# A change to a kernel

A Trainium2 kernel in raw Bass. Each change is traced through the code before it is run; then its result is given, and at the end why.

## The inputs

From the reference program:

~~~python
D_MODEL = 1024
BATCH = 1
SEQ = 256
DEPTH = 4
N_MIXERS = 3
HEAD_DIM = 64
N_HEADS = 12
MIX_WIDTH = N_HEADS * HEAD_DIM
N_MEM = 256
N_MEM_HEADS = 4
MEM_WIDTH = N_MEM_HEADS * HEAD_DIM
ROPE_DIM = HEAD_DIM // 4
ROPE_THETA = 500000.0
POS_OFFSET_RANGE = 8192
IDX_HEADS = 8
IDX_DIM = 64
TOPK_MAX = 256
QBLOCK_A = 64
DIL_PAIRS = ((128, 1), (512, 4), (2048, 16))
B_GROUP_HEADS = 4
B_V_DIM = MIX_WIDTH // B_GROUP_HEADS
MOBA_BLOCK = 256
MOBA_TOPK = 3
QBLOCK_C = 16
D_FF = -(-8 * D_MODEL // (3 * 256)) * 256
ALPHA = (2 * DEPTH) ** 0.25
BETA = (8 * DEPTH) ** -0.25
LN_EPS = 1e-5
WIDTH_A = 3 * MIX_WIDTH + IDX_HEADS * IDX_DIM + IDX_HEADS + IDX_DIM + MEM_WIDTH
WIDTH_BC = 3 * MIX_WIDTH + MEM_WIDTH
DEPTH_2 = 2
CHUNK = 64
D_MIX = D_MODEL
D_RET = D_MIX // 2
D_SB = D_MIX - D_RET
RET_HEADS = 4
RET_HEAD_DIM = D_RET // RET_HEADS
SB_HEADS = 8
SB_HEAD_DIM = D_SB // SB_HEADS
Q_BLOCK = 128
ROPE_BASE = 10000.0
EPS = 1e-6
ADA_SCALE = 0.2
D_IN = sum(SPLIT_SIZES)
def setup_inputs(seed=0):
    out = dict(first_inputs(seed))
    for name, value in second_inputs(seed + 1).items():
        if name != "x":
            out[name + "_2"] = value
    return out
def setup_inputs(seed=0):
    import zlib
    import numpy as np
    out = dict(_drawn_inputs(seed))
    spreads = {}
    factors = {'mem_ln_g': 8.0,
     'mem_ln_b': 8.0,
     'idx_kn_g': 8.0,
     'idx_kn_b': 8.0,
     'norm_g_2': 8.0,
     'b_ada_2': 3.584,
     'final_g_2': 2.796}
    for name, (base, spread) in spreads.items():
        noise = np.random.default_rng([zlib.crc32(name.encode()), seed]).standard_normal(out[name].shape)
        drawn = base * np.exp(spread * noise) if base else spread * noise
        out[name] = __import__('jax').numpy.asarray(drawn.astype(out[name].dtype))
    for name, factor in factors.items():
        out[name] = (out[name] * factor).astype(out[name].dtype)
    return out
~~~

## The kernel

This version passes the check below. Parts that the changes do not touch are left out, as marked.

~~~python
from collections import namedtuple
from contextlib import ExitStack
import numpy as np
import concourse.bass as bass
from concourse import mybir
F32 = mybir.dt.float32
F32R = mybir.dt.float32r
BF16 = mybir.dt.bfloat16
I32 = mybir.dt.int32
ALU = mybir.AluOpType
ACT = mybir.ActivationFunctionType
AX = mybir.AxisListType
P = 128
D = 1024
SEQ = 256
RB = SEQ // P
KC = D // P
KINDS = "ABCA"
LAST = len(KINDS) - 1
HD = 64
NH = 12
MIX = NH * HD
MEM_H = 4
MEMW = MEM_H * HD
IDX_H = 8
IDX_W = IDX_H * HD
# ... lines 27 to 29 left out
DIL = 3
DIL_H = 4
DIL_V = MIX // DIL_H
D_FF = 2816
FF_STEP = 256
FF_STEPS = D_FF // FF_STEP
# ... lines 36 to 39 left out
RET_H, RET_D = 4, 128
SB_H, SB_D = 8, 64
EPS_2 = 1e-6
ROPE_BASE = 10000.0
TW = 2048
BLK = 512
RAW = 3
# ... lines 47 to 53 stand in the diff
    def __init__(self, sem):
        self.sem, self.count, self.value = sem, 0, {}
    def hit(self, key=None, by=1):
        self.count += by
        if key is not None:
            self.value[key] = self.count
        return self.sem
    def at(self, key):
        return self.sem, self.value.get(key, -1)
    def now(self):
        return self.sem, self.count
class Ring:
    def __init__(self, sems, places):
        self.sems, self.places, self.uses = sems, places, 0
    def take(self):
        self.uses += 1
        return self.uses - 1
    def place(self, use):
        return self.places[use % len(self.places)]
    def sem(self, use):
        return self.sems[use % len(self.places)]
    def free(self, use):
        return self.sem(use), use // len(self.places)
    def out(self, use):
        return self.sem(use), use // len(self.places) + 1
# ... lines 79 to 81 left out
    def wait_ge(self, sem, value):
        assert value >= 0
        if self.seen.get(sem.num, 0) < value:
            self.e.wait_ge(sem, value)
            self.seen[sem.num] = value
# ... lines 87 to 93 left out
    def wait_ge(self, sem, value):
        pass
# ... lines 96 to 108 left out
class Plan:
    def __init__(self, gemm, wide, tr):
        self.gemms, self.wide, self.tr = gemm, wide, tr
        self.steps, self.tiles, self.ending = [], [], []
        self.owed, self.given_back, self.rounded, self.used, self.oldest = RING, 0, 0, {}, 0
        self.last, self.xt_uses, self.xt_last, self.before, self.gens = {}, {}, {}, {}, []
        self.blocks, self.ring_of, self.turns, self.units, self.unit_of = {}, {}, {}, {}, []
# ... lines 116 to 120 left out
    def add(self, what, job=None):
        self.steps.append((what, job))
# ... lines 123 to 126 left out
        for _ in range(self.rounded):
            self.add("low")
        self.rounded = 0
    def split(self):
        self.low()
        if self.owed:
            self.owed -= 1
            self.high()
        self.owed, self.given_back = self.owed + self.given_back, 0
    def tile(self, *what):
        self.tiles.append(Tile(*what))
        return len(self.tiles) - 1
    def xt(self, gen, rb, groups=(0, 1)):
        if gen not in self.gens and gen[0] != "mem":
# ... lines 141 to 146 left out
    def gemm(self, t, rb, half, gen, ring, use, kind="block", prompt=False, part=None):
        if part == 0:
            self.add("gemm", Gemm(t, rb, half, gen, ring, use, kind, part))
            return
        for r in range(RB) if kind in BOTH else (rb,):
            self.xt_last[gen, r] = t, rb
        self.last[t] = rb
        self.add("gemm", Gemm(t, rb, half, gen, ring, use, kind, part))
        self.used[t] = self.used.get(t, 0) + 1
        while self.used.get(self.oldest) == RB or self.oldest < t and self.tiles[self.oldest].name == "w_ada_2":
            back = self.tiles[self.oldest].name != "w_ada_2"
            self.given_back, self.owed = self.given_back + (back and not prompt), self.owed + (back and prompt)
            self.oldest += 1
    def step_background(self):
        if self.background and next(self.background[0], self) is self:
            self.background.pop(0)
    def beside(self, *generators):
        self.background[:] = [self.abreast(*self.background, *generators)]
# ... lines 165 to 167 left out
    def on(self):
        self.step_background()
        self.split()
# ... lines 171 to 174 left out
    def block(self, name, layer, cols, gen, then, what="half", late=None):
        uses = [self.gemms.take() for _ in range(RB)]
        for half in range(2):
# ... lines 178 to 189 left out
        uses = [self.gemms.take() for _ in range(2)]
        for half in range(2):
            t = self.tile(name, layer, cols, "half", 4 * half)
# ... lines 193 to 197 left out
    def group(self, blocks, gen, after, prompt=False, more=None):
        t = [[self.tile(name, layer, cols, what, 4 * half) for name, layer, cols, what, _ in blocks]
             for half in range(2)]
        t_more = self.tile(*more[:4], 0) if more else None
        uses_more = []
        for rb in range(RB):
# ... lines 204 to 218 left out
        for rb in range(RB):
# ... lines 220 to 222 left out
    def evacuate(self, where, silu=False, by=("act", "dve")):
        def then(rb, use, tile, ring="gemm"):
            self.blocks[where, rb] = use
            self.ring_of[where] = ring
            self.add("evac", Evac(where, rb, use, tile, silu, by[rb], ring))
        return then
    def turn(self, what, layer, rb, chunks, by):
        use = self.tr.take()
# ... lines 231 to 245 left out
        left = list(generators)
# ... lines 247 to 259 left out
    def memory_norm(self):
        for rb in range(RB):
            self.add("mem_stats", rb)
            self.add("gain", ("mem", rb))
            yield
            self.add("bias", ("mem", rb))
            yield
# ... lines 267 to 286 stand in the diff
                self.xt(("mem",), rb, (g,))
            self.on()
        return then
    def ada_tile(self):
        layer, c, half = self.ada_left.pop(0)
# ... lines 292 to 303 left out
        for rb in range(RB):
            self.add("ki_stats", (layer, rb))
        for rb in range(RB):
            self.add("rope", ("qi", layer, rb))
        yield
        for rb in range(RB):
            self.add("ki_norm", (layer, rb))
        yield
        for rb in range(RB):
            self.turn("qi", layer, rb, range(4), "act")
        yield
        for rb in range(RB):
            self.turn("ki", layer, rb, range(1), "act")
        yield
        for rb in range(RB):
# ... lines 319 to 328 left out
    def turn_heads(self, layer, what, rb, steps=1):
        self.add("rope", (what, layer, rb))
        for _ in range(steps):
# ... lines 332 to 335 left out
        for rb in range(RB):
# ... lines 337 to 340 left out
        pieces = nk // P * (1 if kind == "dil" else len(heads))
# ... lines 342 to 368 left out
        gen, out = ("ff", layer), ("ln2", layer)
# ... lines 370 to 373 left out
                self.add("gate", Ff(layer, step, rb, use, tile))
# ... lines 375 to 378 left out
        def down(step, t, rb, prompt=False, part=None):
# ... lines 380 to 410 left out
        for rb in range(RB):
# ... lines 412 to 453 left out
    def first_layer(self, layer):
        kind, gen, a, mix = KINDS[layer], ("in", layer), KINDS[:layer].count("A"), ("mix", layer)
        w_in = {"A": "w_in_a", "B": "w_in_b", "C": "w_in_c"}[kind]
        at = a if kind == "A" else 0
# ... lines 458 to 462 left out
        def proj(c):
            by = ("act", "act" if kind == "A" and c < 3 else "dve")
# ... lines 465 to 467 left out
        qi = (w_in, at, 3 * MIX, "half", self.evacuate(("qi", layer)))
        def queries(rb):
            def then():
# ... lines 471 to 486 stand in the diff
                uses_more.append(self.wide.take())
                for half in range(2):
                    self.gemm(halves[half], rb, half, gen, "gemm", use, prompt=True)
# ... lines 490 to 498 stand in the diff
                    self.beside(self.indexer_work(layer))
                self.on()
                self.gemm(t_more, rb, 0, gen, "wide", uses_more[rb], prompt=True)
                self.on()
            self.second_half(more, gen, uses_more)
        if layer == 0:
            self.block(w_in, at, 3 * MIX, gen, qi[-1])
            project(0)
            self.add("rope_tables")
            self.add("small")
# ... lines 509 to 515 stand in the diff
            first_columns(proj(0))
            project(1)
        else:
# ... lines 519 to 522 left out
        self.out_and_forward(layer)
    def attention(self, layer, gen, keys, values, tail):
        kind, mix = KINDS[layer], ("mix", layer)
# ... lines 526 to 532 stand in the diff
            self.beside(units)
            self.step_background()
        def keys_turned(rb):
            def then():
                self.beside(self.turn_heads(layer, "k", rb, 2 if kind == "A" and rb == 0 else 1))
                self.step_background() if late else self.on()
# ... lines 539 to 568 stand in the diff
        mix = ("mix", layer)
        key = ("ln1", layer)
        def sums(h):
            def then(rb, use, tile):
                job = Residual(key, rb, h, tile, "gemm", use, True)
# ... lines 574 to 644 left out
        units = [self.stick_breaking(layer, n) for n in range(SB_H // 2)]
# ... lines 646 to 649 left out
    def headed(self, units, steps):
        if steps:
            next(units[0])
            units[0] = self.begun(units[0])
        for _ in range(steps):
            yield
        yield from self.pipelined(units)
# ... lines 657 to 661 left out
        gen, mix = ("sin", layer), ("sout", layer)
# ... lines 663 to 687 left out
        first = [rotations(0), rows] if layer == 0 else [rows_rotations, self.on]
# ... lines 689 to 691 left out
        self.beside(self.pipelined([self.retention(layer, h) for h in range(RET_H)]))
        for c, what in ((4, "sq"), (5, "sk")):
# ... lines 694 to 717 left out
                late.append(Gated(layer, rb, h, tile, "gemm", use))
# ... lines 719 to 757 left out
        for layer in range(len(KINDS)):
            self.first_layer(layer)
        for layer in range(DEPTH_2):
# ... lines 761 to 765 left out
        self.place = {t: g for g, t in enumerate(self.places)}
        steps, highs, lows, done = [], iter(self.places), iter(self.places), 0
        for what, job in self.steps:
# ... lines 769 to 781 left out
def products(e, dst, a_hi, a_lo, b_hi, b_lo, first, last):
    e.matmul(dst, a_hi, b_hi, start=first, stop=False)
    e.matmul(dst, a_hi, b_lo, start=False, stop=False)
    return e.matmul(dst, a_lo, b_hi, start=False, stop=last)
# ... lines 786 to 794 left out
def accumulate(e, pieces, work, nk):
    banks = [pieces[n][0] for n, *_ in work]
    for i, (n, left, right, cols) in enumerate(work):
        dst = pieces[n][1] if cols is None else pieces[n][1][:, nk - cols:nk]
        m = e.matmul(dst, left, right, start=banks[i] not in banks[:i], stop=banks[i] not in banks[i + 1:])
    return m
def unit_keys(j):
# ... lines 802 to 811 stand in the diff
        if part in (6, 7):
            for use in plan.turns["rq" if part == 6 else "rk", layer]:
                engine.wait_ge(*K.turned.at(use))
        elif part == 3:
            engine.wait_ge(*K.turned.at(plan.rets[layer, RET_H - 1].out))
    if where == ("tail", 2):
        engine.wait_ge(*K.mods_stored[0].at(0))
    if where[0] == "sq" and where[1] == 0:
        engine.wait_ge(*K.multiplied.at((plan.down_tile[LAST, FF_STEPS - 1], 1)))
def tensor_program(pe, K):
    e, plan, psum = pe.e, K.plan, K.psum
    def xt(j):
        stage, rb, g = j.gen[0], j.rb, j.g
# ... lines 825 to 829 left out
        elif stage in ("in", "ff"):
# ... lines 831 to 850 left out
        for _ in range(count):
            e.matmul(psum[:, K.wide.place(0), :], K.zeros[:, 0:P], K.zeros[:, :], start=True, stop=True)
    def gemm(j):
        s, rb = plan.place[j.tile] % RING, j.rb
        hi, lo = K.w_hi[:, s, :], K.w_lo[:, s, :]
        pe.wait_ge(*K.halved(j.tile))
        if j.kind == "down":
            first, last = j.half == 0, j.half == FF_STEPS - 1
            if first:
                pe.wait_ge(*K.wide.free(j.use))
            pe.wait_ge(*K.tr.out(plan.ff_turn[j.gen[1], j.half]))
            parts = (0, 1) if j.part is None else (j.part,)
            for h, c in ((h, c) for h in range(2) for c in parts):
                left = [v[:, c, rb * P:rb * P + P] for v in (K.ht_hi[j.half % 4], K.ht_lo[j.half % 4])]
                w = c * D + h * BLK
                m = products(e, psum[:, K.wide.place(j.use) + h, :], left[0], left[1], hi[:, w:w + BLK],
# ... lines 867 to 899 stand in the diff
        rb, layer = j.rb, j.layer
        pe.wait_ge(*K.tr.free(j.use))
        if j.what in ("q", "k", "qi"):
# ... lines 903 to 911 left out
    def dots(j):
        nk = (j.rb + 1) * P
        for what in ("qi", "ki"):
# ... lines 915 to 921 left out
    def scores(j):
        rb, nk = j.rb, unit_keys(j)
        for use in plan.turns["q", j.layer] + plan.turns["k", j.layer]:
            pe.wait_ge(*K.tr.out(use))
        pe.wait_ge(*K.wide.free(j.wide))
        pe.wait_ge(*K.ld_masks.at(0))
# ... lines 928 to 936 stand in the diff
            h = j.heads[0]
            work = [(g, head_cols(K.qt, g * DIL_H + h, rb * P, P), head_cols(K.kt, g * DIL_H + h, 0, nk), None)
# ... lines 939 to 949 left out
    def turn_prob(j):
        nk, slot = unit_keys(j), j.prob % 2
        pieces = [(n, kb) for n in range(1 if j.kind == "dil" else len(j.heads)) for kb in range(nk // P)]
        for g, use in enumerate(j.turns):
# ... lines 954 to 962 left out
    def weigh(j):
        nk, slot, to = unit_keys(j), j.prob % 2, K.tr.place(j.out)
        pe.wait_ge(*K.tr.free(j.out))
        for use in j.turns:
            pe.wait_ge(*K.tr.out(use))
        for n, h in enumerate(j.heads):
            for kb in range(nk // P):
                if j.kind == "mem":
                    c0, w, rows = MEMW + h * HD, HD, K.kv
                else:
                    w, rows = DIL_V if j.kind == "dil" else HD, K.proj
                    c0 = 2 * MIX + h * w
# ... lines 975 to 983 stand in the diff
        layer, step = j
        use = plan.ff_turn[j]
        pe.wait_ge(*K.tr.free(use))
        for rb in range(RB):
            pe.wait_ge(*K.gemms.out(plan.up_use[layer, step, rb]))
# ... lines 989 to 1001 left out
        for use in plan.turns["rq", j.layer] + plan.turns["rk", j.layer]:
# ... lines 1003 to 1008 left out
        h, s, to = j.h, K.ret_s[j.h % 2], K.tr.place(j.out)
        pe.wait_ge(*K.tr.free(j.out))
        pe.wait_ge(*K.wide.out(j.wide))
        for kb in range(RB):
# ... lines 1013 to 1020 left out
        for what in ("sq", "sk"):
# ... lines 1022 to 1033 left out
        on = dict(start=False, skip_group_check=True)
# ... lines 1035 to 1043 left out
        to, weight = K.tr.place(j.out), K.sb_weight[j.pair % 2]
        pe.wait_ge(*K.tr.free(j.out))
        pe.wait_ge(*K.wide.out(j.wide))
        for kb in range(RB):
# ... lines 1048 to 1056 left out
    pieces = {"idle": idle, "xt": xt, "gemm": gemm, "turn": turn, "dots": dots, "scores": scores, "turn_prob": turn_prob,
              "weigh": weigh, "turn_h": turn_h, "ada": ada, "ret_scores": ret_scores,
              "ret_weigh": ret_weigh, "sb_scores": sb_scores, "sb_later": sb_later, "sb_weigh": sb_weigh}
    for what, job in plan.steps:
        if what in pieces:
            pieces[what](job)
def scalar_program(act, K):
    e, plan, psum = act.e, K.plan, K.psum
# ... lines 1065 to 1078 left out
        hi = K.mt_hi if j.gen[0] == "mem" else K.xt_hi
        before = plan.before.get(j.gen)
# ... lines 1081 to 1086 left out
    def rope_tables(_):
# ... lines 1088 to 1090 left out
    def constants(_):
        act.wait_ge(*K.ld_c.at(0))
        e.activation(K.col[:, :], K.col[:, :], ACT.Silu).then_inc(K.cond_silu.hit(0), 1)
    def evac(j):
        if j.by != "act":
# ... lines 1096 to 1103 stand in the diff
        act.wait_ge(*K.turned.at(j.use))
        v = psum[:, K.tr.place(j.use), 0:len(j.chunks) * P]
        if len(j.chunks) > 1:
            v = v.rearrange("p (c s) -> p c s", s=P)
        e.activation(K.turn_to(j), v, ACT.Copy, scale=K.turn_scale(j.what)).then_inc(K.tr.sem(j.use), 1)
# ... lines 1109 to 1125 left out
        nk, slot, joint = unit_keys(j), j.prob % 2, j.kind == "dil"
# ... lines 1127 to 1129 left out
        pieces = score_pieces(K, j.wide, DIL if joint else n_exp, nk, joint)
# ... lines 1131 to 1143 left out
        for g, use in enumerate(j.turns):
# ... lines 1145 to 1157 left out
        layer, step = j
        use = plan.ff_turn[j]
# ... lines 1160 to 1170 left out
        layer, rb = j
# ... lines 1172 to 1191 left out
        e.activation(buf, buf, ACT.Exp, scale=-1.0).then_inc(K.softened.hit(), 1)
        act.wait_ge(*K.softened.now())
        e.activation(buf, buf, ACT.Ln, bias=1.0).then_inc(K.softened.hit((j.layer, j.pair)), 1)
    def sb_halves(j):
        act.wait_ge(*K.kept.at((j.layer, j.pair)))
        if j.pair >= 2:
            act.wait_ge(*K.later_added.at((j.layer, j.pair - 2)))
        e.activation(K.keep_hi[j.pair % 2], K.sb_buf[j.pair % 2],
                     ACT.Copy).then_inc(K.keep_high.hit((j.layer, j.pair)), 1)
    def sb_later(j):
        z = psum[:, K.wide.place(j.wide):K.wide.place(j.wide) + 2, 0:384]
        act.wait_ge(*K.later_added.at((j.layer, j.pair)))
        if j.pair >= 2:
            act.wait_ge(*K.turned.at(plan.sticks[j.layer, j.pair - 2].out))
        e.activation(K.sb_weight[j.pair % 2], z, ACT.Exp).then_inc(K.wide.sem(j.wide), 1)
# ... lines 1207 to 1214 stand in the diff
        if what in pieces:
            pieces[what](job)
    act.wait_ge(*K.stored.now())
def vector_program(v, K):
    e, plan, psum = v.e, K.plan, K.psum
    halves = [slice(h * BLK, h * BLK + BLK) for h in range(2)]
    e.memset(K.zeros[:, :], 0.0).then_inc(K.zeroed.hit(0), 1)
# ... lines 1222 to 1252 left out
        hi, lo = (K.mt_hi, K.mt_lo) if j.gen[0] == "mem" else (K.xt_hi, K.xt_lo)
        at = (slice(None), slice(4 * j.g, 4 * j.g + 4), slice(j.rb * P, j.rb * P + P))
# ... lines 1255 to 1269 left out
        for rb in range(RB):
            e.tensor_scalar(K.ang[:, rb, :], K.inv[:, :], K.pos[:, rb:rb + 1], None,
                            ALU.mult).then_inc(K.stepped.hit(), 1)
        ang, turn, cos = K.ang[:, :, :], K.turns[:, :, :], K.rope_c[:, :, :]
# ... lines 1274 to 1277 left out
        for part in parts:
# ... lines 1279 to 1304 left out
        bank = source.place(j.use) + (j.h if j.key[0] == "ln2" else 0)
# ... lines 1306 to 1317 left out
        key, rb = j
        aggregate(rb, 2, 0, key)
    def gain(j):
        key, rb = j
        at = int(key == "mem")
        rows = K.mem_rows if key == "mem" else K.x
# ... lines 1324 to 1329 left out
    def bias(j):
        key, rb = j
        at = int(key == "mem")
        rows = K.mem_rows if key == "mem" else K.x
        v.wait_ge(*K.ld_bias.at(key))
        v.wait_ge(*K.inverse_root.at((key, rb)))
        for h in range(2):
            row = rows[:, rb, halves[h]]
            v.wait_ge(*K.gained.at((key, rb, h)))
            e.scalar_tensor_tensor(out=row, in0=row, scalar=K.rstd[:, rb, at:at + 1],
                                   in1=K.par[:, D + h * BLK:D + h * BLK + BLK],
                                   op0=ALU.mult, op1=ALU.add).then_inc(K.biased.hit((key, rb, h)), 1)
    def evac(j):
        if j.by != "dve":
# ... lines 1344 to 1351 stand in the diff
        x1, x2 = rows[:, :, 0:half], rows[:, :, half:2 * half]
        both = rows[:, :, 0:2 * half].rearrange("p h (n d) -> p h n d", d=half)
        v.wait_ge(*K.stepped.now())
        v.wait_ge(*K.roped.now())
        v.wait_ge(*K.rotated.now())
        e.tensor_tensor(t[0], both, c, ALU.mult).then_inc(K.stepped.hit(), 1)
        e.tensor_tensor(t[1], both, s, ALU.mult).then_inc(K.stepped.hit(), 1)
# ... lines 1359 to 1361 left out
    def rope(j):
        what, layer, rb = j
# ... lines 1364 to 1369 left out
        rows = K.turn_source(what, rb, layer)[:, 0:heads * HD].rearrange("p (h d) -> p h d", d=HD)
        rotary(rows, heads, ROPE_HALF, K.rope_c[:, rb, :], K.rope_s[:, rb, :],
               [K.rope_t[:, k, 0:2 * heads * ROPE_HALF] for k in range(2)], K.roped, j)
    def turn(j):
        if j.by != "dve":
            return
        dst, n = K.turn_to(j), len(j.chunks) * P
        v.wait_ge(*K.turned.at(j.use))
        e.tensor_scalar(dst, psum[:, K.tr.place(j.use), 0:n].rearrange("p (c s) -> p c s", s=P), K.turn_scale(j.what),
# ... lines 1379 to 1388 stand in the diff
        layer, rb = j
        v.wait_ge(*K.made(("ki", layer), rb))
        e.bn_stats(K.stats[:, rb, 0, :], K.idx[:, rb, IDX_W + IDX_H:IDX_W + IDX_H + HD]).then_inc(K.stepped.hit(), 1)
        aggregate(rb, 1, 0, ("ki", layer))
    def ki_norm(j):
        layer, rb = j
        a, at = KINDS[:layer].count("A"), IDX_W + IDX_H
        ki, ki2 = K.idx[:, rb, at:at + HD], K.idx[:, rb, at + HD:at + 2 * HD]
        v.wait_ge(*K.ld_kn[2 * a].at(0))
        v.wait_ge(*K.ld_kn[2 * a + 1].at(0))
        v.wait_ge(*K.variance.at((("ki", layer), rb)))
        e.scalar_tensor_tensor(out=ki, in0=ki, scalar=K.agg[:, rb, 0, 0:1], in1=K.kn_par[:, 2 * a, :],
                               op0=ALU.subtract, op1=ALU.mult).then_inc(K.stepped.hit(), 1)
# ... lines 1402 to 1410 left out
        rb, nk = j.rb, (j.rb + 1) * P
# ... lines 1412 to 1640 left out
def gpsimd_program(pool, K):
# ... lines 1642 to 1656 left out
    def load_norm(key):
# ... lines 1658 to 1662 left out
        e.dma_start(K.par[:, 0:D], rows(g)).then_inc(K.ld_gain.hit(key, 16), 16)
        e.dma_start(K.par[:, D:2 * D], rows(b)).then_inc(K.ld_bias.hit(key, 16), 16)
    def constants(_):
# ... lines 1666 to 1673 stand in the diff
        pool.wait_ge(*K.tr.out(plan.units[layer - 1, 1][-1].out))
        e.dma_start(K.kv[:, :, :], K.kv_outside[layer - 1]).then_inc(K.ld_kv.hit(layer, 16), 16)
    def power(key, rb, at, n):
# ... lines 1677 to 1753 left out
class Kernel:
    def __init__(self, nc, ctx, T, out):
# ... lines 1756 to 1760 left out
        def signal(name):
            s = Signal(semaphore(name))
            self.signals.append(s)
            return s
# ... lines 1765 to 1771 left out
        with ExitStack() as scope:
            scope.enter_context(nc.sbuf_tensor("below_memt", [P, 4096], F32))
            self.mt_hi = scope.enter_context(nc.sbuf_tensor("memt_high", [P, KC, SEQ], F32R))
            self.mt_lo = scope.enter_context(nc.sbuf_tensor("memt_low", [P, KC, SEQ], F32R))
        with ExitStack() as scope:
            scope.enter_context(nc.sbuf_tensor("below_ht", [P, 2048], F32))
            ht_hi = scope.enter_context(nc.sbuf_tensor("ht_high", [P, 4, 2, SEQ], F32R))
            ht_lo = scope.enter_context(nc.sbuf_tensor("ht_low", [P, 4, 2, SEQ], F32R))
        self.ht_hi, self.ht_lo = [[t[:, n, :, :] for n in range(4)] for t in (ht_hi, ht_lo)]
        with ExitStack() as scope:
            scope.enter_context(nc.sbuf_tensor("below_ada", [P, 12288], F32))
# ... lines 1783 to 1785 left out
        with ExitStack() as scope:
            scope.enter_context(nc.sbuf_tensor("below_keep_high", [P, 2048], F32))
            keep_hi = scope.enter_context(nc.sbuf_tensor("keep_high", [P, 2, 2, 384], F32R))
        with ExitStack() as scope:
            scope.enter_context(nc.sbuf_tensor("below_keep_low", [P, 8704], F32))
            keep_lo = scope.enter_context(nc.sbuf_tensor("keep_low", [P, 2, 2, 384], F32R))
        self.keep_hi, self.keep_lo = [[t[:, n, :, :] for n in range(2)] for t in (keep_hi, keep_lo)]
        arena = sb("arena", [P, 10240])
# ... lines 1794 to 1797 left out
        self.mixed = self.proj[:, :, 0:D]
        self.mem_rows = work[:, 0:2048].rearrange("p (r c) -> p r c", r=RB)
        kv_later = [arena[:, 1024:2048].rearrange("p (r c) -> p r c", r=RB),
# ... lines 1801 to 1807 stand in the diff
        self.kit = arena[:, 9728:9984]
        ff = [arena[:, BLK * n:BLK * n + BLK] for n in range(14)]
# ... lines 1810 to 1863 left out
        self.kv_outside, self.mods_outside = T["kv_outside"], T["mods_outside"]
        self.psum = ctx.enter_context(nc.psum_tensor("psum", [P, 8, BLK], F32))
        self.gemms = Ring([semaphore(f"product_{n}_out") for n in range(2)], (0, 1))
# ... lines 1867 to 1873 stand in the diff
        self.ld_x = [signal(f"ld_x{rb}") for rb in range(RB)]
        self.ld_mem = [signal(f"ld_mem{rb}") for rb in range(RB)]
# ... lines 1876 to 1899 left out
        self.ret_gated, self.sb_gated, self.gated = signal("ret_gated"), signal("sb_gated"), signal("gated")
        self.softened, self.kept, self.later_added = signal("softened"), signal("kept"), signal("later_added")
        self.keep_high, self.keep_low, self.tri_made = signal("keep_high"), signal("keep_low"), signal("tri_made")
# ... lines 1903 to 1932 stand in the diff
        w = TW // PIECES[t]
        return [slice(n * w, n * w + w) for n in range(PIECES[t])]
    def ring(self, name):
        return self.gemms if name == "gemm" else self.wide
    def made(self, where, n):
        return self.ring(self.plan.ring_of.get(where, "gemm")).out(self.plan.blocks[where, n])
    def turn_source(self, what, rb, layer):
        if what in ("qi", "ki"):
            return self.idx[:, rb, 0:IDX_W] if what == "qi" else self.idx[:, rb, IDX_W + IDX_H:IDX_W + IDX_H + 2 * HD]
        if what in ("q", "k"):
            c0 = MIX if what == "k" else 0
            return self.proj[:, rb, c0:c0 + MIX]
        return self.part2({"rq": 0, "rk": 1}[what])[:, rb, :]
    def turn_to(self, j):
        cols = slice(j.rb * P, j.rb * P + P)
# ... lines 1948 to 1955 left out
def stack_kernel(nc, T, out):
    with ExitStack() as ctx:
# ... lines 1958 to 1971 left out
        def _(e):
            scalar_program(Issue(e), K)
        @block.vector
        def _(e):
            vector_program(Issue(e), K)
        @block.gpsimd
        def _(e):
# ... lines 1979 to 1981 left out
def pack_weights(order, inputs):
    w = np.zeros((len(order), P, TW), np.float32)
    def chunks(a):
# ... lines 1985 to 1991 stand in the diff
            own = m[r, c0:min(c0 + BLK, 3 * MIX)]
            if c0 + BLK > 3 * MIX:
# ... lines 1994 to 2002 stand in the diff
        else:
            own = m[cols * FF_STEP:(cols + 1) * FF_STEP, :]
        own = chunks(own)
        w[n, :, 0:own.shape[1]] = own
    return w
def shape_constants():
# ... lines 2009 to 2011 left out
    pieces = [np.eye(P, dtype=np.float32), big(s >= q), big(s <= q)]
# ... lines 2013 to 2061 left out
~~~

## The check

Each version is built for the chip and then run in the instruction-level simulator with its race detector on. The run must end, and the outputs must be finite and agree with the reference within bounds. A version can fail by a data race, a semaphore race, a deadlock, NaN or inf, wrong values, a read of memory that it has not written, or a refusal by the build. The simulator fills memory that was never written with NaN and refuses most reads of bytes that still belong to an earlier tile.

## Change 1, to the kernel above

~~~diff
--- before.py
+++ after.py
@@ -47,7 +47,9 @@
 RING = 5
 PIECES = (4, 2)
 N_TILES = (3 * KINDS.count("A") + len(KINDS) * (2 * (5 + 1 + 2) + 3 * FF_STEPS) + DEPTH_2 * 2 * (6 + 8 + 2))
-BOTH = ("turned", "memory", "tail")
+BOTH = ("turned", "memory", "tail", "queries")
+BESIDE = MEMW + IDX_H + HD
+PAIRS = ((1, 2), (3, 0))
 BIG = -1.0e30
 TAKEN = -3.0e38
 class Signal:
@@ -267,20 +269,23 @@
         self.add("constants")
         self.load_norm(("ln1", 0))
     def memory(self):
-        for layer in (*range(1, len(KINDS)), 0):
-            uses = [self.gemms.take() for _ in range(2)]
-            for half in range(2):
-                t = self.tile("w_mem_kv", layer, 0, "half", 4 * half)
-                for n in range(2):
-                    self.gemm(t, n, half, ("mem",), "gemm", uses[n], "memory")
-                    if half:
-                        self.evacuate(("mem", layer))(n, uses[n], t)
-                    if layer == 1 and not half and not n:
-                        self.memory_rows(1)()
-                    else:
-                        self.on()
-            if layer:
-                self.add("park", layer)
+        self.first_memory_tile = len(self.tiles)
+        for pair in PAIRS:
+            for part, sort in (("keys", "memory"), ("values", "block")):
+                uses = [self.gemms.take() for _ in range(2)]
+                for half in range(2):
+                    t = self.tile("w_mem_kv", pair, part, "pair", 4 * half)
+                    for n in range(2):
+                        self.gemm(t, n, half, ("mem",), "gemm", uses[n], sort)
+                        if half:
+                            self.evacuate((part, pair))(n, uses[n], t)
+                        if t == self.first_memory_tile and not n:
+                            self.memory_rows(1)()
+                        else:
+                            self.on()
+            for layer in pair:
+                if layer:
+                    self.add("park", layer)
     def memory_rows(self, g):
         def then():
             for rb in range(RB):
@@ -471,16 +476,22 @@
                 self.beside(self.turn_heads(layer, "q", rb))
                 self.on()
             return then
-        def narrow(hooks):
-            t, uses = self.tile(w_in, at, None, "narrow", 0), [self.gemms.take() for _ in range(RB)]
-            for rb in range(RB):
-                self.gemm(t, rb, None, gen, "gemm", uses[rb], "narrow")
-                self.blocks[("ki", layer), rb] = uses[rb]
-                self.add("evac_ki", (layer, rb, uses[rb], t))
-                hooks[rb]()
+        def beside_out(rb, use, t):
+            self.blocks[("ki", layer), rb] = self.blocks[("v", layer), rb] = use
+            self.add("evac_ki", (layer, rb, use, t))
+        def beside(hooks):
+            uses = [self.gemms.take() for _ in range(RB)]
+            for half in range(2):
+                t = self.tile(w_in, at, None, "beside", 4 * half)
+                for rb in range(RB):
+                    self.gemm(t, rb, half, gen, "gemm", uses[rb], "beside")
+                    if half:
+                        beside_out(rb, uses[rb], t)
+                    hooks[half][rb]()
         def first_columns(more):
             halves = [self.tile(w_in, at, 3 * MIX, "half", 4 * half) for half in range(2)]
-            t, t_more = self.tile(w_in, at, None, "narrow", 0), self.tile(*more[:4], 0)
+            t = [self.tile(w_in, at, None, "beside", 4 * half) for half in range(2)]
+            t_more = self.tile(*more[:4], 0)
             uses_more = []
             for rb in range(RB):
                 use, use_ki = self.gemms.take(), self.gemms.take()
@@ -490,9 +501,10 @@
                     if half:
                         qi[-1](rb, use, halves[half])
                     self.split()
-                self.gemm(t, rb, None, gen, "gemm", use_ki, "narrow", prompt=True)
-                self.blocks[("ki", layer), rb] = use_ki
-                self.add("evac_ki", (layer, rb, use_ki, t))
+                self.gemm(t[0], rb, 0, gen, "gemm", use_ki, "beside", prompt=True)
+                self.split()
+                self.gemm(t[1], rb, 1, gen, "gemm", use_ki, "beside", prompt=True)
+                beside_out(rb, use_ki, t[1])
                 if rb == 0:
                     late()
                 else:
@@ -509,7 +521,7 @@
             self.beside(self.memory_norm())
             project(1)
             self.drain()
-            narrow([self.memory_rows(0), self.on])
+            beside([[self.on, self.on], [self.memory_rows(0), self.on]])
             self.beside(self.indexer_work(layer))
             self.memory()
         elif kind == "A":
@@ -526,7 +538,7 @@
         own = [self.own_units(layer, rb) for rb in range(RB)]
         mem = [self.memory_unit(layer, rb) for rb in range(RB)]
         ahead = 1 if kind == "B" else 0
-        units = self.headed(own[0] + own[1][:ahead] + mem[:1] + own[1][ahead:] + mem[1:], 1 - ahead)
+        units = self.headed(own[0] + own[1][:ahead] + mem[:1] + own[1][ahead:] + mem[1:], 1 if kind == "C" else 0)
         def begin():
             self.on()
             self.drain()
@@ -539,30 +551,46 @@
             return then
         late = kind == "A" and layer
         self.group([keys], gen, [[self.on, keys_turned(0)], [self.step_background if late else self.on, keys_turned(1)]], True)
-        t_tail, t = [[self.tile(*what[:4], 4 * half) for half in range(2)] for what in (tail, values)]
+        if kind == "A":
+            t_tail = [self.tile(tail[0], tail[1], None, "queries", 0)] * 2
+        else:
+            t_tail = [self.tile(*tail[:4], 4 * half) for half in range(2)]
+        t = [self.tile(*values[:4], 4 * half) for half in range(2)]
         def some(n, tiles, where, sort, hooks):
             use = self.gemms.take()
             for half in range(2):
                 self.gemm(tiles[half], n, half, gen, "gemm", use, sort)
                 if half:
-                    self.evacuate(where)(n, use, tiles[half])
+                    self.evacuate(where, by=("act", "dve") if where[0] != "qm" else ("dve",) * 2)(n, use, tiles[half])
                 hooks[half]()
-        some(1, t_tail, ("tail", layer), "tail", [self.on, begin])
+            return use
+        if kind == "A":
+            some(0, t_tail, ("qm", layer), "queries", [self.on, begin])
+        else:
+            self.blocks[("qm", layer), 0] = some(1, t_tail, ("tail", layer), "tail", [self.on, begin])
         some(0, t, ("proj", layer, 3), "block", [self.on] * 2)
-        some(0, t_tail, ("tail", layer), "tail", [self.on] * 2)
+        if kind != "A":
+            use = some(0, t_tail, ("tail", layer), "tail", [self.on] * 2)
+            for rb in range(RB):
+                self.blocks[("v", layer), rb] = use
         def first_turned():
+            if kind == "A":
+                self.step_background()
             if kind != "B":
                 self.xt(mix, 0, (0,))
-            self.on()
+            self.split() if kind == "A" else self.on()
         def turned():
             if kind == "B":
                 self.step_background()
                 self.xt(mix, 0, (0,))
                 self.split()
+            if kind != "C":
                 self.step_background()
             assert len(self.units[layer, 0]) == len(own[0]) + 1
             self.xt(mix, 0, (1,))
-            if kind != "B":
+            if kind == "A":
+                self.split()
+            elif kind == "C":
                 self.on()
         some(1, t, ("proj", layer, 3), "block", [first_turned, turned])
     def out_and_forward(self, layer):
@@ -802,10 +830,10 @@
     return SEQ if j.kind == "mem" else (j.rb + 1) * P
 def place_left(engine, K, where):
     plan = K.plan
-    if where[:2] == ("proj", 0) and where[2] > 1 or where == ("tail", 0):
+    if where[:2] == ("proj", 0) and where[2] > 1:
         for layer in range(1, len(KINDS)):
             engine.wait_ge(*K.parked[layer].at(0))
-    if where == ("mem", 3):
+    if where[0] in ("keys", "values") and where[1] == PAIRS[1]:
         engine.wait_ge(*K.parked[1].at(0))
     if where[0] == "proj2":
         part, layer = where[2], where[1]
@@ -867,33 +895,31 @@
                              lo[:, w:w + BLK], first and c == 0, last and c == 1)
         else:
             ring = K.gemms if j.ring == "gemm" else K.wide
-            halves = (0, 1) if j.kind == "narrow" else (j.half,)
-            bank, w = ring.place(j.use), IDX_H + HD if j.kind == "narrow" else BLK
-            if 0 in halves:
+            bank, half = ring.place(j.use), j.half
+            w = {"beside": BESIDE, "queries": SEQ}.get(j.kind, BLK)
+            if half == 0:
                 pe.wait_ge(*ring.free(j.use))
             rows_hi, rows_lo = (K.mt_hi, K.mt_lo) if j.gen[0] == "mem" else (K.xt_hi, K.xt_lo)
-            turned = j.kind == "turned" or (j.kind, rb) in (("memory", 0), ("tail", 1))
-            for half in halves:
-                for r in range(RB) if j.kind in BOTH else (rb,):
-                    pe.wait_ge(*K.tr.out(plan.xt_uses[j.gen, r, half]))
-                for k in range(4) if j.part is None else range(2 * j.part, 2 * j.part + 2):
-                    if j.tile < len(PIECES):
-                        pe.wait_ge(*K.taken.at((j.tile, k * PIECES[j.tile] // 4)))
-                    kk = 4 * half + k
-                    at = (kk if j.kind == "narrow" else k) * w
-                    first, last = kk == 0, kk == KC - 1
-                    if j.kind in BOTH:
-                        for n in range(2):
-                            dst, c = psum[:, bank, n * SEQ:n * SEQ + SEQ], at + rb * SEQ
-                            cols = slice(c + n * P, c + n * P + P) if turned else slice(c, c + SEQ)
-                            rows = slice(None) if turned else slice(n * P, n * P + P)
-                            x_hi, x_lo, w_hi, w_lo = rows_hi[:, kk, rows], rows_lo[:, kk, rows], hi[:, cols], lo[:, cols]
-                            both = (w_hi, w_lo, x_hi, x_lo) if turned else (x_hi, x_lo, w_hi, w_lo)
-                            m = products(e, dst, *both, first and n == 0, last and n == 1)
-                    else:
-                        left = [v[:, kk, rb * P:rb * P + P] for v in (rows_hi, rows_lo)]
-                        m = products(e, psum[:, bank, 0:w], left[0], left[1], hi[:, at:at + w], lo[:, at:at + w],
-                                     first, last)
+            turned = j.kind in ("turned", "memory", "queries") or (j.kind, rb) == ("tail", 1)
+            for r in range(RB) if j.kind in BOTH else (rb,):
+                pe.wait_ge(*K.tr.out(plan.xt_uses[j.gen, r, half]))
+            for k in range(4) if j.part is None else range(2 * j.part, 2 * j.part + 2):
+                if j.tile < len(PIECES):
+                    pe.wait_ge(*K.taken.at((j.tile, k * PIECES[j.tile] // 4)))
+                kk = 4 * half + k
+                at = (kk if j.kind == "queries" else k) * w
+                first, last = kk == 0, kk == KC - 1
+                if j.kind in BOTH:
+                    for n in range(2):
+                        dst, c = psum[:, bank, n * SEQ:n * SEQ + SEQ], at + rb * SEQ
+                        cols = slice(c + n * P, c + n * P + P) if turned else slice(c, c + SEQ)
+                        rows = slice(None) if turned else slice(n * P, n * P + P)
+                        x_hi, x_lo, w_hi, w_lo = rows_hi[:, kk, rows], rows_lo[:, kk, rows], hi[:, cols], lo[:, cols]
+                        both = (w_hi, w_lo, x_hi, x_lo) if turned else (x_hi, x_lo, w_hi, w_lo)
+                        m = products(e, dst, *both, first and n == 0, last and n == 1)
+                else:
+                    left = [v[:, kk, rb * P:rb * P + P] for v in (rows_hi, rows_lo)]
+                    m = products(e, psum[:, bank, 0:w], left[0], left[1], hi[:, at:at + w], lo[:, at:at + w], first, last)
         if j.part != 0:
             m.then_inc(K.multiplied.hit((j.tile, rb)), 1)
     def turn(j):
@@ -928,9 +954,9 @@
         if j.kind == "mem":
             if j.layer:
                 pe.wait_ge(*K.ld_kv.at(j.layer))
-            for n in range(2):
-                pe.wait_ge(*K.made(("mem", 0), n))
-            pe.wait_ge(*K.made(("tail", j.layer), 1))
+            for made in K.kv_ready(0):
+                pe.wait_ge(*made)
+            pe.wait_ge(*K.made(("qm", j.layer), 0))
             work = [(n, head_cols(K.qmt, h, rb * P, P), head_cols(K.mkt, h, 0, SEQ), None) for n, h in enumerate(j.heads)]
             bias = []
         elif j.kind == "dil":
@@ -975,9 +1001,13 @@
                     if c0 < 4 * BLK:
                         pe.wait_ge(*K.made(("proj", j.layer, 3), kb))
                     if c0 + w > 4 * BLK:
-                        pe.wait_ge(*K.made(("tail", j.layer), 0))
+                        pe.wait_ge(*K.made(("v", j.layer), kb))
                 c = n * (nk // P) + kb
-                m = e.matmul(psum[:, to, n * w:n * w + w], K.probt[slot][:, c * P:c * P + P], rows[:, kb, c0:c0 + w],
+                if j.kind == "own" and c0 >= 4 * BLK:
+                    right = K.last_values(j.layer, kb)[:, c0 - 4 * BLK:c0 - 4 * BLK + w]
+                else:
+                    right = rows[:, kb, c0:c0 + w]
+                m = e.matmul(psum[:, to, n * w:n * w + w], K.probt[slot][:, c * P:c * P + P], right,
                              start=kb == 0, stop=kb == nk // P - 1)
         m.then_inc(K.turned.hit(j.out), 1)
     def turn_h(j):
@@ -1096,8 +1126,14 @@
             return
         act.wait_ge(*K.multiplied.at((j.tile, j.rb)))
         place_left(act, K, j.where)
-        e.activation(K.evac_to(j.where, j.rb), K.evac_from(j), ACT.Silu if j.silu else ACT.Copy,
-                     scale=K.evac_scale(j.where, j.rb)).then_inc(K.ring(j.ring).sem(j.use), 1)
+        for to, out in zip(K.evac_to(j.where, j.rb), K.evac_from(j)):
+            m = e.activation(to, out, ACT.Silu if j.silu else ACT.Copy, scale=K.evac_scale(j.where, j.rb))
+        m.then_inc(K.ring(j.ring).sem(j.use), 1)
+    def evac_ki(j):
+        layer, rb, use, tile = j
+        act.wait_ge(*K.multiplied.at((tile, rb)))
+        e.activation(K.last_values(layer, rb), psum[:, K.gemms.place(use), 0:MEMW],
+                     ACT.Copy).then_inc(K.values_out.hit((layer, rb)), 1)
     def turn(j):
         if j.by != "act":
             return
@@ -1207,8 +1243,8 @@
     def final(rb):
         act.wait_ge(*K.finished.at(rb))
         e.dma_start(K.out[rb * P:rb * P + P, :], K.x[:, rb, :]).then_inc(K.stored.hit(rb, 16), 16)
-    pieces = {"high": high, "xt": xt, "rope_tables": rope_tables, "constants": constants, "evac": evac, "turn": turn,
-              "dots": dots, "scores": scores, "turn_prob": turn_prob, "gate": gate, "turn_h": turn_h,
+    pieces = {"high": high, "xt": xt, "rope_tables": rope_tables, "constants": constants, "evac": evac, "evac_ki": evac_ki,
+              "turn": turn, "dots": dots, "scores": scores, "turn_prob": turn_prob, "gate": gate, "turn_h": turn_h,
               "ada_halves": ada_halves, "rms": rms, "ret_weigh": ret_weigh, "sb_scores": sb_scores,
               "sb_halves": sb_halves, "sb_later": sb_later, "final": final}
     for what, job in plan.steps:
@@ -1344,8 +1380,9 @@
             return
         v.wait_ge(*K.multiplied.at((j.tile, j.rb)))
         place_left(v, K, j.where)
-        e.tensor_scalar(K.evac_to(j.where, j.rb), K.evac_from(j), K.evac_scale(j.where, j.rb), None,
-                        ALU.mult).then_inc(K.ring(j.ring).sem(j.use), 1)
+        for to, out in zip(K.evac_to(j.where, j.rb), K.evac_from(j)):
+            m = e.tensor_scalar(to, out, K.evac_scale(j.where, j.rb), None, ALU.mult)
+        m.then_inc(K.ring(j.ring).sem(j.use), 1)
     def rotary(rows, heads, half, cos, sin, tmp, done, key):
         t = [w.rearrange("p (h n d) -> p h n d", n=2, d=half) for w in tmp]
         c, s = (w.unsqueeze(1).unsqueeze(1).broadcast_to([P, heads, 2, half]) for w in (cos, sin))
@@ -1379,10 +1416,11 @@
                         None, ALU.mult).then_inc(K.tr.sem(j.use), 1)
     def evac_ki(j):
         layer, rb, use, tile = j
-        bank, rows = psum[:, K.gemms.place(use), :], K.idx[:, rb, :]
+        bank, rows = psum[:, K.gemms.place(use), MEMW:BESIDE], K.idx[:, rb, :]
         v.wait_ge(*K.multiplied.at((tile, rb)))
         e.tensor_scalar(rows[:, IDX_W:IDX_W + IDX_H], bank[:, 0:IDX_H], float((IDX_H * HD) ** -0.5), None,
                         ALU.mult).then_inc(K.stepped.hit(), 1)
+        v.wait_ge(*K.values_out.at((layer, rb)))
         e.tensor_copy(rows[:, IDX_W + IDX_H:IDX_W + IDX_H + HD],
                       bank[:, IDX_H:IDX_H + HD]).then_inc(K.gemms.sem(use), 1)
     def ki_stats(j):
@@ -1666,8 +1704,8 @@
         e.dma_start(K.causal[:, :], T["causal"]).then_inc(K.ld_causal.hit(0, 16), 16)
         e.dma_start(K.masks[:, :], T["masks"]).then_inc(K.ld_masks.hit(0, 16), 16)
     def park(layer):
-        for n in range(2):
-            pool.wait_ge(*K.made(("mem", layer), n))
+        for made in K.kv_ready(layer):
+            pool.wait_ge(*made)
         e.dma_start(K.kv_outside[layer - 1], K.kv_made(layer)).then_inc(K.parked[layer].hit(0, 16), 16)
     def load_kv(layer):
         pool.wait_ge(*K.parked[layer].at(0))
@@ -1801,7 +1839,8 @@
                     arena[:, 2048:5120].rearrange("p (r c) -> p r c", r=RB)[:, :, 0:BLK]]
         self.kv_later = [kv_later[0], kv_later[1], kv_later[0]]
         self.qt = arena[:, 5120:6656].rearrange("p (c s) -> p c s", s=SEQ)
-        self.zeros = arena[:, 9984:10240].bitcast(BF16)
+        self.zeros32 = arena[:, 9984:10240]
+        self.zeros = self.zeros32.bitcast(BF16)
         self.kt = arena[:, 6656:8192].rearrange("p (c s) -> p c s", s=SEQ)
         self.qmt = arena[:, 8192:8704].rearrange("p (c s) -> p c s", s=SEQ)
         self.qit = arena[:, 8704:9728].rearrange("p (c s) -> p c s", s=SEQ)
@@ -1867,7 +1906,7 @@
         self.wide = Ring([semaphore(f"wide_{n}_out") for n in range(2)], (2, 4))
         self.tr = Ring([semaphore(f"turn_{n}_out") for n in range(2)], (6, 7))
         self.first_raw = [signal(f"first_raw_{n}") for n in range(4)]
-        self.zeroed = signal("zeroed")
+        self.zeroed, self.values_out = signal("zeroed"), signal("values_out")
         self.raw = [signal(f"w_raw_{n}") for n in range(RAW)]
         self.high, self.taken, self.multiplied = signal("w_high"), signal("w_taken"), signal("multiplied")
         self.turned, self.xt_high, self.scored = signal("turned"), signal("xt_high"), signal("scored")
@@ -1903,30 +1942,45 @@
         self.finished = signal("finished")
         self.plan = Plan(self.gemms, self.wide, self.tr)
     def width(self, t):
-        return KC * (IDX_H + HD) if self.plan.tiles[t].what == "narrow" else TW
+        return KC // 2 * BESIDE if self.plan.tiles[t].what == "beside" else TW
     def part2(self, c):
         return self.parts[c]
     def kv_made(self, layer):
         return self.kv_later[layer - 1] if layer else self.kv
+    def kv_ready(self, layer):
+        pair = next(pair for pair in PAIRS if layer in pair)
+        return [self.made(("keys", pair), pair.index(layer))] + [self.made(("values", pair), rb) for rb in range(RB)]
+    def last_values(self, layer, rb):
+        if layer == 0:
+            return (self.zeros32, self.ret_s[1][:, 0:MEMW])[rb]
+        return self.proj[:, rb, 4 * BLK:3 * MIX]
     def shift_row(self, layer):
         return self.shift_rows[layer]
     def evac_to(self, where, rb):
         if where[0] == "qi":
-            return self.idx[:, rb, 0:IDX_W]
-        if where[0] == "mem":
-            return self.kv_made(where[1])[:, :, MEMW * rb:MEMW * rb + MEMW]
+            return [self.idx[:, rb, 0:IDX_W]]
+        if where[0] == "keys":
+            return [self.kv_made(where[1][rb])[:, :, 0:MEMW]]
+        if where[0] == "values":
+            return [self.kv_made(layer)[:, rb, MEMW:2 * MEMW] for layer in where[1]]
+        if where[0] == "qm":
+            return [self.qmt]
         if where[0] == "tail":
-            return self.qmt if rb else self.proj[:, :, 4 * BLK:3 * MIX]
+            return [self.qmt if rb else self.proj[:, :, 4 * BLK:3 * MIX]]
         if where[0] in ("sq", "sk"):
-            return (self.sqt if where[0] == "sq" else self.skt)[:, 2 * rb:2 * rb + 2, :]
+            return [(self.sqt if where[0] == "sq" else self.skt)[:, 2 * rb:2 * rb + 2, :]]
         if where[0] == "proj2":
-            return self.part2(where[2])[:, rb, :]
-        return self.proj[:, rb, where[2] * BLK:where[2] * BLK + BLK]
+            return [self.part2(where[2])[:, rb, :]]
+        return [self.proj[:, rb, where[2] * BLK:where[2] * BLK + BLK]]
     def evac_from(self, j):
         bank = self.psum[:, self.ring(j.ring).place(j.use), :]
-        return bank.rearrange("p (n c) -> p n c", n=2) if j.where[0] in ("mem", "tail", "sq", "sk") else bank
+        if j.where[0] == "values":
+            return [bank[:, n * MEMW:n * MEMW + MEMW] for n in range(2)]
+        return [bank.rearrange("p (n c) -> p n c", n=2) if j.where[0] in ("keys", "qm", "tail", "sq", "sk") else bank]
     def evac_scale(self, where, rb):
-        return SB_D ** -0.5 if where[0] == "sq" else HD ** -0.5 if where[0] == "tail" and rb else 1.0
+        if where[0] == "sq":
+            return SB_D ** -0.5
+        return HD ** -0.5 if where[0] == "qm" or where[0] == "tail" and rb else 1.0
     def halved(self, t, whole=False):
         return self.taken.at(t if t >= len(PIECES) else (t, PIECES[t] - 1 if whole else 0))
     def piece_cols(self, t):
@@ -1985,7 +2039,7 @@
         k, n = a.shape
         return a.reshape(k // P, P, n).transpose(1, 0, 2).reshape(P, -1)
     for n, (name, layer, cols, what, k0) in enumerate(order):
-        m = inputs[name][layer]
+        m = inputs[name][layer[0] if what == "pair" else layer]
         r = slice(k0 * P, k0 * P + 4 * P)
         if what == "half" and isinstance(cols, tuple):
             c0 = cols[1] * BLK
@@ -1994,9 +2048,14 @@
                 own = np.concatenate([own, m[r, m.shape[1] - MEMW:]], axis=1)
         elif what == "half":
             own = m[r, cols:cols + BLK]
-        elif what == "narrow":
+        elif what == "pair":
+            c0 = MEMW if cols == "values" else 0
+            own = np.concatenate([inputs[name][n][r, c0:c0 + MEMW] for n in layer], axis=1)
+        elif what == "beside":
             c0 = 3 * MIX + IDX_W
-            own = m[:, c0:c0 + IDX_H + HD]
+            own = np.concatenate([m[r, 4 * BLK:3 * MIX], m[r, c0:c0 + IDX_H + HD]], axis=1)
+        elif what == "queries":
+            own = m[:, m.shape[1] - MEMW:]
         elif what == "up":
             c0 = cols * FF_STEP
             own = np.concatenate([m[r, c0:c0 + FF_STEP], m[r, D_FF + c0:D_FF + c0 + FF_STEP]], axis=1)
~~~

### Trace

1. Hunks in order.
   - Constants: BOTH gains "queries"; BESIDE = 256+8+64 = 328; PAIRS = (1,2),(3,0).
   - `memory`: memory key/value tiles built per layer pair, keys turned, values plain; parks per pair.
   - `narrow` becomes `beside`: two half tiles, holding the last 256 value columns plus the indexer columns.
   - `attention`: kind A gets one "queries" tile; kinds B and C keep the tail; the background steps move.
   - `place_left`: the waits of ("tail", 0) and ("mem", 3) are replaced.
   - Tensor `gemm`, `scores`, `weigh`: new widths, waits and value source.
   - Scalar and vector `evac` loop over lists; `evac_ki` is split over both engines with the new semaphore `values_out`.
   - `park`, `kv_ready`, `last_values`, `zeros32`, `evac_to`, `evac_from`, `evac_scale`, `width`, `pack_weights` follow.

2. Tile counts. Is N_TILES still true? Memory had 4 layers × 2 = 8 tiles; now 2 pairs × 2 parts × 2 = 8. Kind A loses one tail tile and gains one beside tile: net 0. The constant stands.

3. Widths. "beside" is 4 × 328 = 1312 = `KC // 2 * BESIDE`, and `at = k * w` ends at 3·328+328 = 1312. "queries" packs 8 × 256 = 2048 = TW with `at = kk * w`, last slice 1792 to 2048. "pair" is 4 × 512 = 2048. One output bank holds 512 fp32, so 328 fits.

4. Memory keys. With `c = at + rb * SEQ`, rb 0 takes layer pair[0]'s 256 columns and rb 1 takes pair[1]'s. `turned` holds for both, giving head columns × 256 positions in two halves of the bank. `evac_to` writes `kv_made(where[1][rb])[:, :, 0:MEMW]`, shape [P, 2, 256], and `evac_from` rearranges the bank to the same shape. Values run as "block": bank columns 0:256 go to pair[0] row rb, 256:512 to pair[1]. `weigh` reads `c0 = MEMW + h * HD` of row kb: a match.

5. Reuse of the staging area. Layers 1 and 3 share `kv_later[0]`. The second pair's keys and values both meet `engine.wait_ge(*K.parked[1].at(0))`, and the park of layer 1 is added after the first pair. `kv_ready(layer)` waits for the one key block and both value blocks, covering everything parked or read. No cycle appears: pool's park waits only for earlier evacuations.

6. Evacuation in two instructions. Only the last carries `then_inc`. Could a reader see the first one's output unfinished? Values for pair[0] come from the first instruction. The Trainium skill's PSUM page says the ScalarE and VectorE queues are strict FIFO, with updates firing on instruction completion. It does not say outright that completion of the later covers the earlier; strict FIFO through one pipeline supports it, but the printed lines do not add a second semaphore. This stays a small risk.

7. Query tile. `[self.tile(...)] * 2` is one tile used by gemms half 0 and half 1, rb 0, so `used` reaches 2 = RB and it returns once. `K.multiplied.hit((j.tile, rb))` runs twice under one key; the second value replaces the first, so the evacuation waits for the complete product, provided the tensor program is traced first. `start` is true only at kk 0, n 0, and `stop` at kk 7, n 1. Output goes to `qmt` scaled by HD^-0.5, and `scores` waits `made(("qm", layer), 0)`. B and C alias that key to tail use 1.

8. Values under the new name. `weigh` waits `made(("v", layer), kb)`. For A this is the beside product's ring release, raised by VectorE's `tensor_copy` after `v.wait_ge(*K.values_out.at((layer, rb)))`, so ScalarE's write precedes it. For B and C it is tail use 0 for both rows. Heads 8 to 11 have c0 = 2048 to 2240, indices 0 to 192 of the new 256-wide source; heads 0 to 7 end at exactly 2048.

9. Layer 0 destination. Row 0 goes to `zeros32`, arena 9984:10240. Does something still read zeros? VectorE's memset raises `zeroed`; the printed reader is `idle`, which writes the bank of `K.wide.place(0)`; its printed lines take no ring wait, which fits only a use before that ring's first job. ScalarE waits for `multiplied` of the beside tile, so earlier PE matmuls are done. The steps placing `idle` are left out. Row 1 goes to `ret_s[1]`, whose allocation is left out; retention belongs to the second stack. The old `("tail", 0)` wait guarded proj columns which layer 0 no longer writes there, so its removal is consistent.

10. Layer 3 destination. `proj[:, rb, 2048:2304]` is written earlier than before. Its old readers are layer 2's `weigh` matmuls, which precede on PE; the feed-forward slots there feed the norm from which layer 3's rows come. The wait on `multiplied` follows both.

11. Bank sharing in `evac_ki`. ScalarE reads bank columns 0:256 after `multiplied`; VectorE's `tensor_scalar` reads 256:264 of the same bank after the same wait, with `values_out` awaited only before the copy. Two reads are therefore unordered. The PSUM page of the Trainium skill says that two engines in one bank and quadrant collide, read against read included, on silicon. The question is whether the check counts it: no byte is written by either, so as a data race there is no conflicting pair. A bank check that counts reads would object here.

12. Weight ring. `first_columns` in layer 3 holds 2 + 2 + 1 = 5 live tiles, exactly RING = 5, where four lived before. Is there a stall? Each gemm gets one `split` after it, including the new one between `t[0]` and `t[1]`, so one more high is issued for the one more tile. The next tile is needed only in `second_half`, after rb 1 has returned the first tiles in order. The starting balance of `owed` comes from left-out lines; the printed count balances.

13. Schedule steps for A. Formerly: one delay, then begin 1, hooks 2 + 2, so five steps before the first `xt(mix, 0, (0,))` and six before the second. Now there is no delay: begin 1, hooks 2, `first_turned` 1 = four, and `turned` one more = five. Subtracting the old delay gives 4 and 5 both times, so the unit-count assertion sees the same progress. C keeps its delay and `on`; B's steps are unchanged. The value block 3 product of row 0 stays directly after `begin`, where B already ran undelayed.

14. Forecast. Counts, shapes, packing, and waits for renamed blocks close. The riskiest access is the unordered pair of reads of one bank in `evac_ki`; the bank's release is closed by `v.wait_ge(*K.values_out.at((layer, rb)))`, and no write meets either read. Next come `ret_s[1]` and the five-tile ring, both resting partly on unseen lines. A pass is expected, with a bank conflict as the leading alternative.

Verdict before the run: it passes the check (chance of passing: 66 in 100).

### Result

The version failed with a data race.

~~~text
PsumBankConflict: PSUM bank conflict (core 0): Activation READ(psum) and the earlier DVE READ(psum) both use PSUM bank 0, partitions 0-31, and nothing orders them: the earlier instruction is DVE instruction #53 and engine Activation is only synchronized with DVE instructions through #33.
Prior Instruction I-11000 : DVE TensorScalarPtr wait:S[multiplied]>=15 out=[dt.float32@work_set+2560:[[4096, 128], [1, 8]]] in=[dt.float32@psum_set+256:[[4096, 128], [1, 8]], 0.04419417382415922] op0=AluOpType.mult reverse0=False op1=AluOpType.bypass reverse1=False apply_transpose=False is_tensor_scalar_addr=False is_scalar_tensor_tensor=False is_tensor_tensor_scan=False negate_second_output=False  update:S[vector_step]++1
Current Instruction I-9258 : ACT Activation wait:S[multiplied]>=15 out=[dt.float32@arena_set+9984:[[10240, 128], [1, 256]]] in=[dt.float32@psum_set:[[4096, 128], [1, 256]], 0, 1, 0] func=ActivationFunctionType.Copy  update:S[values_out]++1
~~~

## Trying a fix

Step 11 found this. ScalarE's I-9258 reads columns 0:256 of PSUM bank 0 and DVE's I-11000 reads the eight columns at 256; both wait only for `multiplied` 15. The check counts reads. `values_out` must be awaited before `tensor_scalar`, not merely before `tensor_copy`.

~~~diff
--- before.py
+++ after.py
@@ -1419,7 +1419,7 @@
         bank, rows = psum[:, K.gemms.place(use), MEMW:BESIDE], K.idx[:, rb, :]
         v.wait_ge(*K.multiplied.at((tile, rb)))
+        v.wait_ge(*K.values_out.at((layer, rb)))
         e.tensor_scalar(rows[:, IDX_W:IDX_W + IDX_H], bank[:, 0:IDX_H], float((IDX_H * HD) ** -0.5), None,
                         ALU.mult).then_inc(K.stepped.hit(), 1)
-        v.wait_ge(*K.values_out.at((layer, rb)))
         e.tensor_copy(rows[:, IDX_W + IDX_H:IDX_W + IDX_H + HD],
                       bank[:, IDX_H:IDX_H + HD]).then_inc(K.gemms.sem(use), 1)
~~~

Both VectorE reads of the bank now follow ScalarE's completed read, and the last of them still releases the ring. ScalarE's `evac_ki` waits only for `multiplied`, so moving the wait closes no cycle through it, and no count changes. What remains is a second fault hidden behind the first: the `ret_s[1]` or `zeros32` destination, the five-tile ring, or a bank shared elsewhere. These rest partly on unseen lines, but a pass is likely. Chance of passing: 82 in 100.

The patched version passed the check.

The pass confirms that awaiting `values_out` before `tensor_scalar` ends the reported conflict, and no second fault showed behind it; the patched version was not run on a chip. The patch cures the fault: every read by VectorE of the product's bank follows ScalarE's. It gives up only the overlap of the `tensor_scalar` with ScalarE's copy, which the bank forbids.

## Why change 1 failed

The deciding rule is on the PSUM page of the Trainium skill: two engines in one bank and quadrant collide, reads against reads included, at disjoint columns too. A chip would be harmed if the reads overlap (not run): `PSUM_COLLISION` and wrong data. Before the change VectorE alone evacuated the indexer columns' product, so its own queue kept the reads of that bank apart.

The trace in hindsight. Step 11 found the exact pair and cited the right page, then set it aside: "no byte is written by either, so as a data race there is no conflicting pair". It assumed that a conflict needs a write. Step 14 leaned on the same assumption with "no write meets either read" and kept the bank conflict only as the leading alternative. The rule that step 11 had quoted was enough to forecast the failure.

Step 8 holds for what it claims, that ScalarE's write precedes the ring's release; but in the failing version `values_out` ordered only VectorE's second instruction after ScalarE's, not its first.

Step 1 says that the waits of `("tail", 0)` and `("mem", 3)` are replaced. Only the second is; the first is removed, as step 9 says. This has no part in the failure.

Step 10 names layer 2's `weigh` matmuls and the feed-forward slots as the earlier users of the `proj` columns. The patched version keeps that destination, and the simulator accepted it.

To carry over. When two of TensorE, ScalarE and VectorE access the same quadrant of one PSUM bank, as in an evacuation split over two engines, check that every access of one engine there is ordered against every access of the other, reads and disjoint columns included; a wait before only the second of two reads leaves the first one open.
